# A change to a kernel

A Trainium2 kernel in Tile for eight cores. Each change is traced through the code before it is run; then its result is given, and at the end why.

## The inputs

From the reference program:

~~~python
D_MODEL = 1024
BATCH = 1
SEQ = 512
DEPTH = 2
HG_HEADS = 4
HG_DIM = 64
HG_WIDTH = HG_HEADS * HG_DIM
HG_CHUNK = 64
ATT_HEADS = 4
ATT_DIM = 64
ATT_WIDTH = ATT_HEADS * ATT_DIM
IDX_HEADS = 8
IDX_DIM = 64
TOPK_MAX = 256
Q_BLOCK = 128
ROPE_THETA = 10000.0
SSM_HEADS = 8
SSM_HEADDIM = 64
SSM_WIDTH = SSM_HEADS * SSM_HEADDIM
SSM_GROUPS = 2
SSM_STATE = 128
SSM_CONV = 4
SSM_CHUNK = 128
CONV_CH = SSM_WIDTH + 2 * SSM_GROUPS * SSM_STATE
MIX_WIDTH = HG_WIDTH + ATT_WIDTH + SSM_WIDTH
IN_SPLITS = (HG_WIDTH, HG_WIDTH, HG_WIDTH, HG_WIDTH,
             ATT_WIDTH, ATT_DIM, ATT_DIM, IDX_HEADS * IDX_DIM, IDX_DIM, IDX_HEADS,
             SSM_WIDTH, CONV_CH, SSM_HEADS)
IN_WIDTH = (4 * HG_WIDTH + ATT_WIDTH + 2 * ATT_DIM + IDX_HEADS * IDX_DIM + IDX_DIM + IDX_HEADS
            + SSM_WIDTH + CONV_CH + SSM_HEADS)
D_FF = 2816
EPS = 1e-6
NEG_BIG = -1e30
kernel_name = "hybrid_hgrn2_dsa_ssd_macaron_adaln"
~~~

The reference program's inputs, by name, type and shape, before any split over the cores:

~~~text
x: bfloat16 [1, 512, 1024]
c: bfloat16 [1, 1024]
w_ada: bfloat16 [2, 1024, 9216]
b_ada: bfloat16 [2, 9216]
norm_g: bfloat16 [2, 3, 1024]
w_ffn_gu: bfloat16 [2, 2, 1024, 5632]
w_ffn_down: bfloat16 [2, 2, 2816, 1024]
w_in: bfloat16 [2, 1024, 3536]
w_out: bfloat16 [2, 1024, 1024]
lb_logits: bfloat16 [2, 256]
hg_norm_g: bfloat16 [2, 256]
idx_k_norm_g: bfloat16 [2, 64]
idx_k_norm_b: bfloat16 [2, 64]
conv_w: bfloat16 [2, 4, 1024]
conv_b: bfloat16 [2, 1024]
dt_bias: bfloat16 [2, 8]
a_log: bfloat16 [2, 8]
d_skip: bfloat16 [2, 8]
ssm_norm_g: bfloat16 [2, 512]
final_norm_g: bfloat16 [1024]
~~~

## The kernel

This version passes the check below. Parts that the changes do not touch are left out, as marked.

~~~python
import numpy as np
import ml_dtypes
import concourse.bass as bass
from concourse import mybir
BF = mybir.dt.bfloat16
F32 = mybir.dt.float32
U16 = mybir.dt.uint16
AF = mybir.ActivationFunctionType
OP = mybir.AluOpType
AX = mybir.AxisListType
ET = mybir.EngineType
D = 1024
NT = 512
R = 8
TO = 64
DFF = 2816
FL = 352
MT = ((0, 128), (128, 128), (256, 96))
EPS = 1e-6
NEG = -1e30
NIT = 8
STOP = 9
LEVELS = (64, 32, 16, 8, 4, 2, 1)
GRP = [list(range(8))]
def input_shard_spec():
    m = ("core_a", "core_b", "hbm")
    return {
        "x": (None, m, None),
        "c": (None, m),
        "w_ada": (None, m, None),
        "w_ffn_down": (None, None, m, None),
    }
def _consts():
# ... lines 34 to 36 left out
    def add(name, a):
        nonlocal off
        full = np.zeros((128, a.shape[1]), np.float32)
        full[: a.shape[0]] = a
        cols[name] = (off, a.shape[1])
        parts.append(full)
        off += a.shape[1]
    i128 = np.eye(128, dtype=np.float32)
    add("ident", i128)
    add("o1024", np.full((128, 128), 1.0 / 1024, np.float32))
    rot = np.zeros((128, 128), np.float32)
# ... lines 48 to 63 left out
    t = np.arange(128)[None, :]
    add("tones", np.concatenate([(s <= t).astype(np.float32), np.ones((128, 384), np.float32)], 1))
    add("dneg", np.where(s <= t, 0.0, NEG).astype(np.float32))
    dup = np.zeros((64, 128), np.float32)
# ... lines 68 to 70 left out
    add("i2", np.tile(np.eye(64, dtype=np.float32), (2, 2)))
# ... lines 72 to 95 left out
    rope = np.stack([np.tile(np.cos(ang), (4, 1)), np.tile(np.sin(ang), (4, 1))], 1).astype(np.float32)
# ... lines 97 to 100 left out
def kernel(tc, ins, outs):
    nc = tc.nc
    V, S, P, T, Q = nc.vector, nc.scalar, nc.gpsimd, nc.tensor, nc.sync
# ... lines 104 to 114 left out
    with es, nc.allow_non_contiguous_dma("small loads"), nc.allow_low_precision("bf16 activations"):
        K = es.enter_context(tc.sbuf_pool(name="keep", bufs=1))
        W = es.enter_context(tc.sbuf_pool(name="wts", bufs=1))
        B2 = es.enter_context(tc.sbuf_pool(name="work2", bufs=2))
        B1 = es.enter_context(tc.sbuf_pool(name="work1", bufs=1))
        PS = es.enter_context(tc.psum_pool(name="ps", bufs=4))
        PSS = es.enter_context(tc.psum_pool(name="pss", bufs=1))
        PSN = es.enter_context(tc.psum_pool(name="psn", bufs=1))
        PS2 = es.enter_context(tc.psum_pool(name="ps2", bufs=1))
        def psum(shape=None, dt=F32):
            t = PS.tile([128, 512], F32, name="pst", tag="pst")
            return t
        gate = {"on": None}
        def ldma(out, in_):
            i = nc.sync.dma_start(out=out, in_=in_)
            if gate["on"] is not None:
                tc.add_manual_dep(
                    i.ins,
                    gate["on"].ins.name,
                    mybir.DependencyInfo(mybir.DependencyClass.Sync, mybir.DependencyReason.DATA),
                    reason="keeps the queue free for the exchanges",
                )
            return i
        xr = B1.tile([64, D], BF, name="xr", tag="t3")
        ldma(out=xr[:], in_=ins["x"][0, :, :])
        nfirst = 256
        cb = K.tile([128, cols["gt"][0] + 128], BF, name="cblob")
        ldma(out=cb[:, 0:nfirst], in_=d_blob[:, 0:nfirst])
        crow = K.tile([128, 1], BF, name="crow")
        ldma(out=crow[:], in_=ins["c"][0, :].unsqueeze(1))
        def load_ada(l, j):
            wa = B2.tile([128, 3072], BF, name="wada")
            ldma(out=wa[:], in_=ins["w_ada"][l, :, j * 3072 : (j + 1) * 3072])
            return wa
        wa0 = [load_ada(0, 0)]
        def C(name):
            if name == "triu":
                return C("tones")[:, 0:128]
            if name == "ones":
                return C("tones")[:, 128:256]
            o, n = cols[name]
            return cb[:, o : o + n]
        ident = C("ident")
        def load_gu(l, i):
            gu = B2.tile([128, 8, 2 * FL], BF, name="gu")
            src = ins["w_ffn_gu"][l, i].rearrange("(kt p) n -> p kt n", p=128)
            ldma(out=gu[:, :, 0:FL], in_=src[:, :, bass.ds(pid * FL, FL)])
            ldma(out=gu[:, :, FL : 2 * FL], in_=src[:, :, bass.ds(pid * FL + DFF, FL)])
            return gu
        def load_dn(l, i):
            dn = B2.tile([128, 3, D], BF, name="dn")
            sd = ins["w_ffn_down"][l, i]
            ldma(out=dn[:, 0:2, :], in_=sd[0:256, :].rearrange("(m p) n -> p m n", p=128))
            ldma(out=dn[0:96, 2, :], in_=sd[256:352, :])
            return dn
        def load_ffn(l, i):
            gu = load_gu(l, i)
            return gu, load_dn(l, i)
        def load_mix(l):
            w = ins["w_in"][l].rearrange("(kt p) n -> p kt n", p=128)
            wF = W.tile([128, 8, 640], BF, name="wF")
            wT = W.tile([128, 8, 98], BF, name="wT")
            wO = W.tile([128, 8, 1032], BF, name="wO")
            def ld(dst, o, n):
                ldma(out=dst, in_=w[:, :, bass.ds(o, n)])
# ... lines 180 to 192 left out
        def load_mix2(l):
            ld, wF, wO = mixrest[l]
            ld(wF[:, :, 256:320], pid * 64 + 2504, 64)
            ld(wF[:, :, 320:384], pid * 64 + 1992, 64)
            ld(wF[:, :, 384:512], gr * 128 + 3016, 128)
            ld(wF[:, :, 512:640], gr * 128 + 3272, 128)
            ld(wO[:, :, 776:1032], 768, 256)
        def load_out(l):
            woh = W.tile([96, 8, D], BF, name="woh")
            woa = W.tile([128, 2, D], BF, name="woa")
            wo = ins["w_out"][l]
            ldma(out=woh[64:96, :, :], in_=wo[0:256, :].rearrange("(r p) n -> p r n", p=32))
            ldma(out=woh[0:64, :, :], in_=wo[512:1024, :].rearrange("(r p) n -> p r n", p=64))
            ldma(out=woa[:], in_=wo[256:512, :].rearrange("(a p) n -> p a n", p=128))
            return woh, woa
        ffw = {}
        gu00 = load_gu(0, 0)
        st1 = K.tile([128, 128], BF, name="st1")
        ldma(out=st1[0:48, :], in_=ins["norm_g"].rearrange("l i (t p) -> (l i t) p", p=128))
        ldma(out=st1[48:56, :], in_=ins["final_norm_g"].rearrange("(t p) -> t p", p=128))
        stb = K.tile([72, 2, 128], BF, name="stb")
        ldma(out=stb[:], in_=ins["b_ada"].rearrange("l (t p) -> t l p", p=128))
        onesf = K.tile([128, 1], F32, name="onesf")
        V.memset(onesf[:], 1.0)
        ini = K.tile([128, 2], F32, name="ini")
        bisc = K.tile([128, NIT, 3], F32, name="bisc")
        for hf in range(2):
            rows = slice(64 * hf, 64 * hf + 64)
            for e in range(2):
                kv = 2 * e + hf + 1
                V.memset(ini[rows, e : e + 1], kv / 5.0)
                for it in range(NIT):
                    w0 = 0.2 ** (it + 1)
                    if e == 0:
                        P.memset(bisc[rows, it, 0:1], w0)
                    P.memset(bisc[rows, it, e + 1 : e + 2], kv * (w0 if it == NIT - 1 else w0 - w0 / 5))
        dgs = [K.tile([128, 4, 128], BF, name=f"dg{j}") for j in range(3)]
        dskd = K.tile([64, 64], BF, name="dskd")
        identf = K.tile([64, 64], F32, name="identf")
        V.tensor_copy(identf[:], ident[0:64, 0:64])
        epsc = K.tile([128, 1], F32, name="epsc")
        V.memset(epsc[:], EPS)
        def bc(ap, n):
            return ap.unsqueeze(2).to_broadcast([ap.shape[0], ap.shape[1], n])
        phase = {"set": None, "pre": None, "users": []}
        def dep(frm, to):
            tc.add_manual_dep(
                frm.ins, to.ins.name, mybir.DependencyInfo(mybir.DependencyClass.NoSync, mybir.DependencyReason.DATA), reason="act table"
            )
        def table(name):
            old = phase["users"]
            pre = S.preload_act_table_set(name)
            for u in old:
                dep(pre, u)
            phase.update(set=name, pre=pre, users=[])
        SETS = {
            AF.Exp: "natural_log_exp_and_others",
            AF.Ln: "natural_log_exp_and_others",
            AF.Silu: "silu_and_others",
        }
        def act(out, in_, func, **kw):
            need = SETS.get(func)
            if need is not None:
                assert phase["set"] == need, (func, phase["set"])
            i = S.activation(out, in_, func, **kw)
            if need is not None:
                dep(i, phase["pre"])
                phase["users"].append(i)
            return i
        EXPSET = "natural_log_exp_and_others"
        SILUSET = "silu_and_others"
        def rsqrt(ps, parts, n, tag):
            t = B1.tile([128, n], F32, name=tag)
            act(t[parts, :], ps, AF.Ln, bias=epsc[parts, :])
            act(t[parts, :], t[parts, :], AF.Exp, scale=-0.5)
            return t
        xT = K.tile([128, 8, TO], F32, name="xT")
        lastpe = [None]
        def keep_warm(n):
            p = PS2.tile([128, 1024], F32, name="ps2")
            for k in range(n):
                dep(T.matmul(p[:, 0:512], ident, C("tones"), start=True, stop=True), lastpe[0])
        def rstd_of_x():
            sq = B1.tile([128, 8, TO], BF, name="sq")
            for hf in range(2):
                act(sq[:, 4 * hf : 4 * hf + 4, :], xT[:, 4 * hf : 4 * hf + 4, :], AF.Square)
            ps = psum()
            for d in range(8):
                lastpe[0] = T.matmul(ps[:, 0:TO], C("o1024"), sq[:, d, :], start=d == 0, stop=d == 7)
            return rsqrt(ps[:, 0:TO], slice(0, 128), TO, "rsx")
        def allgather(mine, name, shape, dt):
            every = B1.tile([128, 8] + shape, dt, name=name)
            pat = "R p " + " ".join("abc"[: len(shape)])
            pat = pat + " -> S p R " + " ".join("abc"[: len(shape)])
            with tc.collective(replica_groups=GRP, shared_outs=[every[:]], sems=1) as cc:
                (rv,) = cc.sems
                n = cc.remote_dma_broadcast_einops(every[:], mine, remote_sem=rv, repeat=pat)
                cc.wait_inc(rv, n, acquire=[every[:]])
            return every
        class Pair:
            def __init__(self, shape, dt, names, repeat=None, rearrange=None, tiles=None):
                self.dst = tiles or [B1.tile(shape, dt, name=nm) for nm in names]
                self.kw = dict(repeat=repeat) if repeat else dict(rearrange=rearrange)
            def __enter__(self):
                self.blk = tc.collective(replica_groups=GRP, shared_outs=[t[:] for t in self.dst], sems=2)
                self.cc = self.blk.__enter__()
                self.sems = list(self.cc.sems)
                self.n = []
                return self
            def send(self, k, src):
                self.n.append(self.cc.remote_dma_broadcast_einops(self.dst[k][:], src, remote_sem=self.sems[k], **self.kw))
            def wait(self, k):
                self.cc.wait_inc(self.sems[k], self.n[k], acquire=[self.dst[k][:]])
            def __exit__(self, *a):
                if a[0] is None:
                    self.wait(0)
                    self.wait(1)
                return self.blk.__exit__(*a)
        AGP = "R p a b -> S p R a b"
        def alltoall(src, name, parts, f, dt):
            dst = B1.tile([parts, 8, f], dt, name=name)
            with tc.collective(replica_groups=GRP, shared_outs=[dst[:]], sems=1) as cc:
                (rv,) = cc.sems
                n = cc.remote_dma_broadcast_einops(dst[:], src[:], remote_sem=rv, rearrange="R p S f -> S p R f")
                cc.wait_inc(rv, n, acquire=[dst[:]])
            return dst
        class Behind:
            def __init__(self, eng, cur, key):
                self.eng, self.cur, self.key = eng, cur, key
            def __getattr__(self, name):
                f = getattr(self.eng, name)
                def g(*a, **k):
                    r_ = f(*a, **k)
                    if self.key in self.cur:
                        dep(r_, self.cur[self.key])
                    return r_
                return g
        table(EXPSET)
        sc_ = K.tile([128, 1], BF, name="silc")
        ce = K.tile([128, 2], F32, name="ce")
        act(ce[:, 0:1], crow[:], AF.Exp, scale=-1.0)
        V.tensor_scalar_add(ce[:, 1:2], ce[:, 0:1], 1.0)
        V.reciprocal(ce[:, 0:1], ce[:, 1:2])
        V.tensor_mul(sc_[:], ce[:, 0:1], crow[:])
        mod = K.tile([128, 2, 72], F32, name="mod")
        def ada_mv(l, wa, tag):
            n = 24 * len(wa)
            ps = psum()
            for j in range(n):
                T.matmul(ps[:, j : j + 1], wa[j // 24][:, (j % 24) * 128 : (j % 24 + 1) * 128], sc_[:], start=True, stop=True)
            pm = B1.tile([128, n], F32, name="pm" + tag)
            V.tensor_copy(pm[:], ps[:, 0:n])
            return allgather(pm[:], "evm" + tag, [n], F32)
        def ada_fin(l, ev, j0, n):
            red = V.tensor_reduce(mod[:, l, j0 : j0 + n], ev[:].rearrange("p r j -> p j r"), AX.X, OP.add)
            V.tensor_add(mod[:, l, j0 : j0 + n], mod[:, l, j0 : j0 + n], bada[:, l, j0 : j0 + n])
            return red
        evm0 = ada_mv(0, wa0[0:1], "a")
        ps = PS.tile([128, 1024], BF, name="pstb", tag="pst")
        for d in range(8):
            T.transpose(ps[:, d * TO : d * TO + TO], xr[:, d * 128 : (d + 1) * 128], ident[0:64, 0:64])
        V.tensor_copy(xT[:].rearrange("p d t -> p (d t)"), ps[:, 0:512])
        r0 = rstd_of_x()
        hx = B2.tile([128, 8, TO], BF, name="hown")
        with Pair([128, 8, 4, TO], BF, ("every0", "every1"), repeat=AGP) as pr_:
            for hf in range(2):
                ds_ = slice(4 * hf, 4 * hf + 4)
                V.tensor_mul(hx[:, ds_, :], xT[:, ds_, :], r0[:].unsqueeze(1).to_broadcast([128, 4, TO]))
                pr_.send(hf, hx[:, ds_, :])
        ev0 = pr_.dst
        ps = PS.tile([128, 1024], BF, name="pstb", tag="pst")
        T.transpose(ps[:, 0:56], st1[0:56, :], ident[0:56, 0:56])
        ng = K.tile([128, 56], F32, name="ng")
        V.tensor_copy(ng[:], ps[:, 0:56])
        bada = K.tile([128, 2, 72], F32, name="bada")
        for l in range(2):
            ps = PS.tile([128, 1024], BF, name="pstb", tag="pst")
            T.transpose(ps[:, 0:72], stb[:, l, :], ident[0:72, 0:72])
            V.tensor_copy(bada[:, l, :], ps[:, 0:72])
        Am = K.tile([128, 2, 3, 8], F32, name="Am")
        Gm = K.tile([128, 2, 3, 8], F32, name="Gm")
        def modprep(l, i):
            scl = mod[:, l, 24 * i + 8 : 24 * i + 16]
            V.scalar_tensor_tensor(Am[:, l, i, :], scl, 1.0, ng[:, (l * 3 + i) * 8 : (l * 3 + i) * 8 + 8], OP.add, OP.mult)
            V.tensor_scalar_mul(Gm[:, l, i, :], mod[:, l, 24 * i + 16 : 24 * i + 24], 1.0 if i == 1 else 0.5)
        gate["on"] = ada_fin(0, evm0, 0, 24)
        modprep(0, 0)
        st2 = K.tile([32, 2, 128], BF, name="st2")
        V.memset(st2[:], 0.0)
        hs = K.tile([1, 2, 3], BF, name="hs")
        lbrow = K.tile([1, 2, 64], BF, name="lbrow")
        smalls = [
            (lbrow[:], ins["lb_logits"][:, bass.ds(hd * 64, 64)].unsqueeze(0)),
            (st2[0:8, :, 0:64], ins["ssm_norm_g"].rearrange("l (r p) -> r l p", p=64)),
            (st2[0:8, :, 64:96], ins["hg_norm_g"].rearrange("l (r p) -> r l p", p=32)),
            (st2[25:26, :, 64:128], ins["idx_k_norm_g"][:, :].unsqueeze(0)),
            (st2[26:27, :, 64:128], ins["idx_k_norm_b"][:, :].unsqueeze(0)),
        ]
        for j, (o, n) in enumerate(((pid * 64, 64), (gr * 128 + 512, 128), (gr * 128 + 768, 128))):
            smalls.append((st2[8 + 5 * j : 12 + 5 * j, :, 0:n], ins["conv_w"].rearrange("l k c -> k l c")[:, :, bass.ds(o, n)]))
            smalls.append((st2[12 + 5 * j : 13 + 5 * j, :, 0:n], ins["conv_b"][:, :].unsqueeze(0)[:, :, bass.ds(o, n)]))
        for j, nm in enumerate(("dt_bias", "a_log", "d_skip")):
            smalls.append((hs[:, :, j : j + 1], ins[nm][:, bass.ds(pid, 1)].unsqueeze(0)))
        def some(n):
            for _ in range(min(n, len(smalls))):
                o_, i_ = smalls.pop(0)
                ldma(out=o_, in_=i_)
        ffw[0, 0] = (gu00, load_dn(0, 0))
        some(3)
        wa0.append(load_ada(0, 1))
        some(4)
        wa0.append(load_ada(0, 2))
        some(3)
        ldma(out=cb[:, nfirst:], in_=d_blob[:, nfirst:])
        some(2)
        ropo = K.tile([128, 2, TO], F32, name="ropo")
# ... lines 409 to 411 left out
        rope = K.tile([128, 2, NT], F32, name="rope")
        ldma(out=rope[:], in_=d_rope[:, :, :])
        some(9)
        mk = K.tile([128, 5, 128], U16, name="mk")
        clt = K.tile([128, 8, 128], BF, name="clt")
        cneg = K.tile([64, NT], BF, name="cneg")
        def load_consts():
            ldma(out=cneg[:], in_=d_cneg[bass.ds(pid * TO, TO), :])
            ldma(out=clt[:], in_=d_cl[:, :, :])
            ldma(out=mk[:], in_=d_masks[:, :, :])
        prm = K.tile([128, 2, 32], F32, name="prm")
        hsb = K.tile([128, 2, 3], F32, name="hsb")
        lbr = K.tile([128, 2, 256], F32, name="lbr")
        lbt = K.tile([128, 64], F32, name="lbt")
        def params(si):
            for l in range(2):
                ps = PS.tile([128, 1024], BF, name="pstb", tag="pst")
                dep(T.transpose(ps[:, 0:32], st2[:, l, :], ident[0:32, 0:32]), si)
                V.tensor_copy(prm[:, l, :], ps[:, 0:32])
                ps = psum()
                T.matmul(ps[:, 0:3], C("ones")[0:1, :], hs[:, l, :], start=True, stop=True)
                V.tensor_copy(hsb[:, l, :], ps[:, 0:3])
                act(hsb[:, l, 1:2], hsb[:, l, 1:2], AF.Exp)
                V.tensor_scalar_mul(hsb[:, l, 1:2], hsb[:, l, 1:2], -1.0)
            ps = psum()
            T.matmul(ps[:, 0:128], C("ones")[0:1, :], lbrow[:].rearrange("p a b -> p (a b)"), start=True, stop=True)
            V.tensor_copy(lbt[:], ps[:, 64:128])
            V.tensor_sub(lbt[:], ps[:, 0:64], lbt[:])
# ... lines 440 to 446 left out
        def norm_h(l, i):
            xa = B1.tile([128, 8, TO], F32, name="xa", tag="t1")
            xb = B1.tile([128, 8, TO], F32, name="xb", tag="t2")
            h = B2.tile([128, 8, TO], BF, name="hown")
# ... lines 451 to 453 left out
            r = rstd_of_x()
            keep_warm(4 if i == 1 else 10)
            with Pair([128, 8, 4, TO], BF, ("every0", "every1"), repeat=AGP) as pr_:
                for hf, q_ in enumerate(hs_):
# ... lines 458 to 464 left out
        def ffn(l, i, ev, mid=None, wait=None):
            gu, dn = ffw[l, i]
            table(SILUSET)
            actv = B1.tile([128, 3, NT], BF, name="act", tag="actv")
            p2 = PS2.tile([128, 1024], F32, name="ps2")
            pp = [[psum()[:], psum()[:]], [psum()[:], psum()[:]], [p2[:, 0:512], p2[:, 512:1024]]]
            for kt in range(8):
                for m, (mo, mw) in enumerate(MT):
                    for g in range(2):
                        T.matmul(
                            pp[m][g][0:mw, :].rearrange("p (r j) -> p r j", r=8),
                            gu[:, kt, g * FL + mo : g * FL + mo + mw],
                            ev[kt // 4][:, :, kt % 4, :],
                            start=kt == 0,
                            stop=kt == 7,
                        )
            for m, (mo, mw) in enumerate(MT):
                sg = B2.tile([128, NT], BF, name="sg")
                si = act(sg[0:mw, :], pp[m][0][0:mw, :], AF.Silu)
                V.tensor_mul(actv[0:mw, m, :], sg[0:mw, :], pp[m][1][0:mw, :])
            table(EXPSET)
            if mid is not None:
                mid(si)
            snd = B1.tile([128, 2, 8, 4, TO], BF, name="snd", tag="big")
            with Pair([128, 8, 256], BF, ("rc0", "rc1"), rearrange="R p S f -> S p R f") as pr_:
                for d in range(8):
                    pd = psum()
                    for m, (mo, mw) in enumerate(MT):
                        T.matmul(pd[:], dn[0:mw, m, d * 128 : (d + 1) * 128], actv[0:mw, m, :], start=m == 0, stop=m == 2)
                    src = pd[:].rearrange("p (s j) -> p s j", s=8)
                    gs = Gm[:, l, 2 * i, d : d + 1]
                    if d % 2 == 0:
                        V.tensor_scalar_mul(snd[:, d // 4, :, d % 4, :], src, gs)
                    else:
                        act(snd[:, d // 4, :, d % 4, :], src, AF.Identity, scale=gs)
                    if d % 4 == 3:
                        hf = d // 4
                        pr_.send(hf, snd[:, hf].rearrange("p s d j -> p s (d j)"))
            rcs = pr_.dst
            if wait is not None:
                wait()
            pt = psum()
            for hf in range(2):
                for r in range(8):
                    T.matmul(pt[:, 256 * hf : 256 * hf + 256], ident, rcs[hf][:, r, :], start=r == 0, stop=r == 7)
                q_ = slice(4 * hf, 4 * hf + 4)
                V.tensor_add(xT[:, q_, :], xT[:, q_, :], pt[:, 256 * hf : 256 * hf + 256].rearrange("p (d j) -> p d j", d=4))
        def prep(l):
            pr = prm[:, l, :]
            for j, np_ in enumerate((64, 128, 128)):
                for k in range(4):
                    P.tensor_scalar_mul(dgs[j][0:np_, k, 0:np_], ident[0:np_, 0:np_], pr[0:np_, 8 + 5 * j + k : 9 + 5 * j + k])
            P.tensor_scalar_mul(dskd[:], ident[0:64, 0:64], hsb[0:64, l, 2:3])
        def mixer(l, h, ev, early_loads, late_loads):
            wF, wT, wO = mixw[l]
            pr = prm[:, l, :]
            pqi = psum()
            for j in range(6):
                for kt in range(8):
                    T.matmul(pqi[:, j * 64 : j * 64 + 64], wO[:, kt, j * 128 : j * 128 + 128], h[:, kt, :], start=kt == 0, stop=kt == 7)
            pw = psum()
            wiv = wO[:, :, 768:776].rearrange("p k (m b r) -> p k b r m", b=2, r=2)
            for b in range(2):
                for kt in range(8):
                    T.matmul(
                        pw[64 * b : 64 * b + 64, 0:4].rearrange("p (r m) -> p r m", r=2),
                        h[:, kt, :],
                        wiv[:, kt, b, :, :],
                        start=kt == 0,
                        stop=kt == 7,
                    )
            wm = B1.tile([128, 8], F32, name="wm")
            dep(V.tensor_reduce(wm[:], wF[:, :, 192:256], AX.X, OP.add), hlast[0])
            V.tensor_scalar_mul(wm[:], wm[:], 1.0 / 64)
            wFc = B1.tile([128, 8, 128], BF, name="wFc")
            P.tensor_copy(wFc[:, :, 0:64], wF[:, :, 128:192])
            V.tensor_sub(wFc[:, :, 64:128], wF[:, :, 192:256], bc(wm[:], 64))
            qr = B1.tile([128, 6, TO], BF, name="qr")
            V.tensor_copy(qr[:].rearrange("p j t -> p (j t)"), pqi[:, 0:384])
            prq = psum()
            T.matmul(prq[:, 0:384], C("rot"), qr[:].rearrange("p j t -> p (j t)"), start=True, stop=True)
            qf = B1.tile([128, 6, TO], BF, name="qf")
            qt1 = B1.tile([128, 6, TO], F32, name="qt1", tag="t1")
            qt2 = B1.tile([128, 6, TO], F32, name="qt2", tag="t2")
            cs_ = ropo[:, 0, :].unsqueeze(1).to_broadcast([128, 6, TO])
# ... lines 550 to 553 left out
            wq = B1.tile([128, 4], F32, name="wq")
            V.tensor_copy(wq[:], pw[:, 0:4])
            dw = B1.tile([128, 4, 128], BF, name="dw")
            for a in range(4):
                P.tensor_scalar_mul(dw[:, a, :], C("i2"), wq[:, a : a + 1])
            gm = B1.tile([96, 8, TO], BF, name="gm")
            P.tensor_copy(gm[0:64, :, :], bc(pr[0:64, 0:8], TO))
            def projF(o, lo=0, hi=8, p=None, w=wF):
                if p is None:
                    p = psum()
                for kt in range(lo, hi):
                    T.matmul(
                        p[:].rearrange("p (r j) -> p r j", r=8), w[:, kt, o : o + 128], ev[kt // 4][:, :, kt % 4, :], start=kt == 0, stop=kt == 7
                    )
                return p
            xpad = B1.tile([64, NT + 4], BF, name="xpad")
            bpad = B1.tile([128, NT + 4], BF, name="bpad")
            cpad = B1.tile([128, NT + 4], BF, name="cpad")
            for t in (xpad, bpad, cpad):
                P.memset(t[:, 0:3], 0.0)
            zr = B1.tile([64, NT], BF, name="zr")
            with tc.high_priority(offset=400):
                pk = projF(0, w=wFc)
                isq = B1.tile([128, NT], BF, name="isq", tag="isq")
                act(isq[64:128, :], pk[64:128, :], AF.Square)
                kr = B1.tile([128, NT], BF, name="kr")
# ... lines 580 to 587 left out
            with tc.high_priority(offset=400):
                pvr = psum()
                T.matmul(pvr[64:128, :], C("o64")[64:128, :], isq[64:128, :], start=True, stop=True)
                irs = rsqrt(pvr[64:128, :], slice(64, 128), NT, "irt")
                iy = B1.tile([128, NT], F32, name="iy", tag="t3")
# ... lines 593 to 595 left out
            ff = B1.tile([64, NT], F32, name="ff")
            qh = B1.tile([128, 256], BF, name="qh")
# ... lines 598 to 603 left out
            with tc.high_priority(offset=400):
                prk = psum()
                T.matmul(prk[:], C("rot"), kr[:], start=True, stop=True)
                kt1 = B1.tile([128, NT], F32, name="kt1", tag="t1")
                kt2 = B1.tile([128, NT], F32, name="kt2", tag="t2")
                kf = B1.tile([128, NT], BF, name="kf")
# ... lines 610 to 612 left out
            with tc.high_priority(offset=400):
                pkw = psum()
                T.matmul(pkw[:], C("swp"), kf[:], start=True, stop=True)
                kf2 = B1.tile([128, NT], BF, name="kf2")
                S.copy(kf2[:], pkw[:])
            big = B1.tile([128, 4096], BF, name="mixbig", tag="big")
            rl = big[:, 0:2048].rearrange("p (a t) -> p a t", a=4)
            pscr = PSS.tile([128, 512], F32, name="pscr", tag="pscr")
            with tc.high_priority(offset=400):
                for r in (1, 0):
                    rows = slice(64 * r, 64 * r + 64)
                    src = kf if r == 1 else kf2
                    for m in range(2):
                        a = 2 * r + m
                        p = psum()
                        for b in range(2):
                            T.matmul(p[64 * b : 64 * b + 64, :], qf[rows, 2 + 2 * m + b, :], src[rows, :], start=True, stop=True)
                        if m == 0:
                            lastr = act(rl[:, a, :], p[:], AF.Relu)
                        else:
                            V.tensor_relu(rl[:, a, :], p[:])
                for n, a in enumerate((2, 3, 0, 1)):
                    T.matmul(pscr[:], dw[:, a, :], rl[:, a, :], start=n == 0, stop=n == 3, skip_group_check=True)
                lohi = B1.tile([128, 2], F32, name="lohi")
                V.tensor_reduce(lohi[:, 0:1], pscr[:], AX.X, OP.min)
                V.tensor_reduce(lohi[:, 1:2], pscr[:], AX.X, OP.max)
                T.matmul(pscr[:], C("dup")[0:64, :], cneg[:], start=False, stop=True, skip_group_check=True)
                ssb = B1.tile([128, NT], F32, name="ssb", tag="t3")
                S.copy(ssb[:], pscr[:])
                rng = B1.tile([128, 1], F32, name="rng")
                V.tensor_sub(rng[:], lohi[:, 1:2], lohi[:, 0:1])
                stp = B1.tile([128, NIT, 3], F32, name="stp")
                V.tensor_scalar_mul(stp[:], bisc[:], rng[:])
                t0 = B1.tile([128, 2], F32, name="t00")
                V.tensor_scalar(t0[:], ini[:], rng[:], lohi[:, 0:1], OP.mult, OP.add)
            thr = B1.tile([128, 1], F32, name="thr")
            msend = B1.tile([96, 8, TO], BF, name="msend")
            pna = PSN.tile([128, 512], F32, name="pna", tag="pn")
            pnb = PSS.tile([128, 512], F32, name="pnb", tag="pscr")
            t0b = B1.tile([128, 2], F32, name="t0b")
            P.tensor_sub(t0b[:], t0[:], stp[:, 0, 1:3])
            cur = {}
            def crit():
                ta, tb = t0[:, 0:1], t0[:, 1:2]
                bs = t0b
                for it in range(NIT):
                    jk = B2.tile([128, NT], BF, name="jk")
                    jk2 = B1.tile([128, NT], BF, name="jk2")
                    cna = B2.tile([128, 1], F32, name="cna")
                    cnb = B2.tile([128, 1], F32, name="cnb")
                    cur["s"] = act(jk[:], ssb[:], AF.Sign, bias=ta, scale=-1.0, accum_out=cna[:])
                    cur["v"] = V.tensor_scalar(jk2[:], ssb[:], tb, None, OP.is_ge, OP.add, accum_out=cnb[:])
                    ia = B2.tile([128, 1], BF, name="ia")
                    P.tensor_scalar(ia[:], cna[:], 256.5, None, OP.is_le)
                    ib = B2.tile([128, 1], BF, name="ib")
                    P.tensor_scalar(ib[:], cnb[:], 127.5, None, OP.is_ge)
                    for p_ in (pna, pnb):
                        T.matmul(p_[:, it : it + 1], C("i2"), ia[:], start=True, stop=False)
                        cur["t"] = T.matmul(p_[:, it : it + 1], C("i2"), ib[:], start=False, stop=True)
                    if it == NIT - 1:
                        V.scalar_tensor_tensor(thr[:], pnb[:, it : it + 1], stp[:, it, 0:1], bs[:, 0:1], OP.mult, OP.add)
                    else:
                        t2a = B2.tile([128, 1], F32, name="t2a")
                        t2b = B2.tile([128, 1], F32, name="t2b")
# ... lines 677 to 679 left out
                        bs = B2.tile([128, 2], F32, name="bs")
# ... lines 681 to 683 left out
                ngm = B1.tile([128, NT], BF, name="ngm")
                pa = [
                    PSS.tile([128, 512], F32, name="pa0", tag="pscr"),
                    PSN.tile([128, 512], F32, name="pa1", tag="pn"),
                ]
                for r in range(2):
                    src = kf if r == 0 else kf2
                    for b in range(2):
                        T.matmul(
                            pa[r][64 * b : 64 * b + 64, :],
                            qf[64 * r : 64 * r + 64, b, :],
                            src[64 * r : 64 * r + 64, :],
                            start=True,
                            stop=False,
                            skip_group_check=True,
                        )
                V.tensor_scalar(ngm[:], ssb[:], thr[:], NEG, OP.is_lt, OP.mult)
                mx = B1.tile([128, 2], F32, name="mx")
                rs = B1.tile([128, 2], F32, name="rs")
                ri = B1.tile([128, 2], F32, name="ri")
                pe = big[:, 2048:3072].rearrange("p (a t) -> p a t", a=2)
                dri = B1.tile([128, 2, 128], BF, name="dri")
                for a in range(2):
                    T.matmul(pa[a][:], ident, ngm[:], start=False, stop=True, skip_group_check=True)
                    V.tensor_reduce(mx[:, a : a + 1], pa[a][:], AX.X, OP.max)
                    V.tensor_scalar_mul(mx[:, a : a + 1], mx[:, a : a + 1], -0.125)
# ... lines 710 to 712 left out
                for a in range(2):
                    V.reciprocal(ri[:, a : a + 1], rs[:, a : a + 1])
                    V.tensor_scalar_mul(dri[:, a, :], ident, ri[:, a : a + 1])
                    pt = psum()
                    for j in range(4):
                        T.matmul(pt[:, j * 128 : j * 128 + 128], pe[:, a, j * 128 : j * 128 + 128], dri[:, a, :], start=True, stop=True)
                    if a == 0:
                        S.copy(pT[:, a, :, :].rearrange("p j t -> p (j t)"), pt[:])
                    else:
                        V.tensor_copy(pT[:, a, :, :].rearrange("p j t -> p (j t)"), pt[:])
                    yield
                pav = psum()
# ... lines 725 to 736 left out
            mixa = B1.tile([128, 2, TO], BF, name="mixa")
            hv = B1.tile([128, 4, 32], BF, name="hv")
            av = B1.tile([128, 4, 64], BF, name="av")
            dtr = B1.tile([128, 4], F32, name="dtr")
            sz = B1.tile([64, NT], BF, name="sz")
            fx = []
            def actx(*a, **k):
                r_ = act(*a, **k)
                if "s" in cur:
                    dep(r_, cur["s"])
                return r_
            VX, SX, TX = Behind(V, cur, "v"), Behind(S, cur, "s"), Behind(T, cur, "t")
# ... lines 749 to 764 left out
            def early():
# ... lines 766 to 771 left out
                sgt = B1.tile([96, 8, TO], BF, name="sgt")
# ... lines 773 to 787 left out
                table(SILUSET)
                dep(phase["pre"], lastr)
                actx(sz[:], zr[:], AF.Silu)
                actx(sgt[64:96, :, :], sgt[64:96, :, :], AF.Silu)
                for j, np_ in enumerate((64, 128, 128)):
                    f = B1.tile([np_, NT], BF, name=f"fx{j}")
# ... lines 794 to 798 left out
            dts = B1.tile([128, 4], F32, name="dts")
            ms = B1.tile([128, 1280], BF, name="ms")
            mo = (0, 512, 896, 1152, 1280)
            def ssm_a():
                t1 = B1.tile([128, 4], F32, name="t1s")
                t2 = B1.tile([128, 4], F32, name="t2s")
# ... lines 805 to 808 left out
                dta = B1.tile([128, 4], F32, name="dta")
                VX.tensor_scalar_mul(dta[:], dts[:], hsb[:, l, 1:2])
                dh = B1.tile([128, 2, 4], BF, name="dh")
# ... lines 812 to 816 left out
                for j in range(4):
                    for a in range(2):
                        TX.matmul(
                            pcs[:, 128 * j : NT],
                            dh[:, a, j : j + 1].to_broadcast([128, 128]),
                            C("tones")[:, 0 : NT - 128 * j],
                            start=j == 0 and a == 0,
                            stop=j == 3 and a == 1,
                            skip_group_check=True,
                        )
                for a in range(2):
                    TX.matmul(pcc[:, 0:4], C("triu"), dh[:, a, :], start=a == 0, stop=False, skip_group_check=True)
                for a in range(2):
                    for j in range(3):
                        TX.matmul(
# ... lines 832 to 835 left out
                            stop=a == 1 and j == 2,
                            skip_group_check=True,
                        )
                yield
                ncs = B1.tile([128, 4], F32, name="ncs")
                VX.tensor_scalar_mul(ncs[:], pcc[:, 0:4], -1.0)
                dgm = B1.tile([128, 4, 128], F32, name="dgm", tag="t1")
# ... lines 843 to 852 left out
            def ssm_b():
                xs, bm, cm = fx
                pxt = PS.tile([128, 1024], BF, name="pstb", tag="pst")
                for j in range(4):
                    TX.transpose(pxt[:, j * 64 : j * 64 + 64], xs[:, j * 128 : j * 128 + 128], ident[0:64, 0:64])
                xdt = B1.tile([128, 4, 64], BF, name="xdt")
                VX.tensor_mul(xdt[:], pxt[:, 0:256].rearrange("p (j d) -> p j d", j=4), bc(dts[:], 64))
                for j in range(4):
                    p = psum()
                    TX.matmul(p[:, 128 * j : NT], bm[:, 128 * j : 128 * j + 128], cm[:, 128 * j : NT], start=True, stop=True)
                    mj = ms[:, mo[j] : mo[j + 1]]
                    VX.tensor_mul(mj, p[:, 128 * j : NT], mj)
                    if j != 2:
                        yield
                py = psum()
                TX.matmul(py[0:64, :], dskd[:], xs[:], start=True, stop=False, skip_group_check=True)
                for j in range(4):
                    TX.matmul(py[0:64, 128 * j : NT], xdt[:, j, :], ms[:, mo[j] : mo[j + 1]], start=False, stop=j == 3, skip_group_check=True)
                VX.tensor_mul(msend[0:64, :, :].rearrange("p s j -> p (s j)"), py[0:64, :], sz[:])
                yield
            def hgrn():
# ... lines 874 to 877 left out
                u = B1.tile([128, 256], F32, name="hu")
# ... lines 879 to 881 left out
                ls = B1.tile([128, 256], F32, name="hls")
                VX.scalar_tensor_tensor(ls[:], fl, 0.0, u[:], OP.min, OP.subtract)
                kl = B1.tile([128, 256], F32, name="hkl")
                VX.tensor_sub(kl[:], ls[:], fl)
                yield
                kT = B1.tile([128, 4, 64], BF, name="hkT")
                kT2 = kT[:].rearrange("p b k -> p (b k)")
                lh = B1.tile([128, 2, 256], BF, name="hlh")
                if l == 0:
# ... lines 891 to 893 left out
                    VX.scalar_tensor_tensor(lh[:, 1, :], ls[:], fmin, lh[:, 0, :], OP.max, OP.subtract)
                else:
                    lf = u
                    actx(kl[:], kl[:], AF.Exp)
# ... lines 898 to 907 left out
                pkt = PS.tile([128, 1024], BF, name="pstb", tag="pst")
                for b in range(4):
                    r0_ = 64 * (b // 2)
                    TX.transpose(pkt[r0_ : r0_ + 64, (b % 2) * 128 : (b % 2) * 128 + 128], kT[:, b, :], ident)
                yield
                kh = B1.tile([128, 256], BF, name="hkh")
                VX.tensor_copy(kh[:], pkt[:, 0:256])
                yield
                ee = B1.tile([128, 2, 8, 128], BF, name="hee", tag="rc0")
                qq = B1.tile([128, 2, 8, 128], BF, name="hqq", tag="rc1")
                kk = B1.tile([128, 2, 7, 128], BF, name="hkk", tag="actv")
                for c in range(2):
                    pD = PS2.tile([128, 1024], F32, name="ps2")
# ... lines 921 to 936 left out
                s4 = B1.tile([128, 4, 128], BF, name="s4")
# ... lines 938 to 953 left out
                ebe = B1.tile([128, 256], BF, name="ebe")
                actx(ebe[:], pbe[:, 0:256], AF.Exp)
                eto = B1.tile([128, 2], F32, name="eto")
                actx(eto[:], pbe[:, 257:259], AF.Exp)
                ke = B1.tile([128, 4, 64], BF, name="ke")
# ... lines 959 to 961 left out
                for h2 in range(2):
                    for b in range(3):
                        TX.matmul(pst3[64 * h2 : 64 * h2 + 64, b * 32 : b * 32 + 32], ke[:, b, :], hv[:, b, :], start=True, stop=True)
                yield
                sst = B1.tile([128, 3, 32], F32, name="sst")
                VX.tensor_copy(sst[:].rearrange("p a b -> p (a b)"), pst3[:, 0:96])
                Hb = B1.tile([128, 3, 32], BF, name="Hb")
                H2 = B1.tile([128, 32], F32, name="H2")
# ... lines 970 to 973 left out
                pdg = B1.tile([128, 256], BF, name="pdg")
                VX.tensor_mul(pdg[:], kh[:], qh[:])
                for c in range(2):
                    TX.matmul(pst3[:, 128 + 2 * c : 130 + 2 * c], pdg[:, c * 128 : c * 128 + 128], C("hsel"), start=True, stop=True)
                hvd = B1.tile([128, 4, 32], BF, name="hvd")
                VX.tensor_mul(
# ... lines 980 to 984 left out
                for n2 in range(3):
                    p = PS2.tile([128, 1024], F32, name="ps2")
                    nm = 2 if n2 < 2 else 1
                    for a in range(2):
                        rows = slice(64 * a, 64 * a + 64)
                        for m in range(nm):
                            n = 2 * n2 + m
                            for c in range(2):
                                o0 = a * 512 + m * 256 + c * 128
                                if n == 0:
                                    TX.matmul(p[:, o0 : o0 + 128], kk[rows, c, 2, :], qq[rows, c, 2, :], start=True, stop=True)
                                    for lv, (M, offs) in enumerate(((64, (0,)), (32, (0, 64)))):
                                        for o in offs:
                                            TX.matmul(
                                                p[o : o + M, o0 + o + M : o0 + o + 2 * M],
                                                kk[rows, c, lv, o : o + M],
                                                qq[rows, c, lv, o + M : o + 2 * M],
                                                start=True,
                                                stop=True,
                                                tile_position=(64 * a, o),
                                            )
                                else:
                                    TX.matmul(p[:, o0 : o0 + 128], kk[rows, c, n + 2, :], qq[rows, c, n + 2, :], start=True, stop=True)
                    pv4 = p[:].rearrange("p (a m x) -> p a m x", a=2, m=2)
                    for m in range(nm):
# ... lines 1010 to 1017 left out
                for i in range(4):
                    a, c = i // 2, i % 2
                    mm = [(hv[:, i, :], s4[:, i, :]), (hvd[:, i, :], ident)]
                    if i > 0:
                        mm.append((Hb[64 * a : 64 * a + 64, i - 1, :], qq[64 * a : 64 * a + 64, c, 7, :]))
# ... lines 1023 to 1029 left out
            def step(w):
                g_ = live.get(w)
                if g_ is None:
                    return False
                with tc.high_priority(offset={"c": 600, "h": 300}.get(w, 0)):
                    try:
                        next(g_)
                        return True
                    except StopIteration:
                        live[w] = None
                        return False
# ... lines 1041 to 1058 left out
            msq = B1.tile([96, 8, TO], BF, name="msq", tag="isq")
            act(msq[:], mrc[:], AF.Square)
            mg = B1.tile([96, 8, TO], BF, name="mg")
# ... lines 1062 to 1068 left out
            for hh in range(4):
                for k in range(2):
                    lastpe[0] = T.matmul(pst_[64:96, hh * 64 : hh * 64 + 64], sl[0:96, 64:96], msq[:, 2 * hh + k, :], start=k == 0, stop=k == 1)
            keep_warm(5)
            mr = rsqrt(pst_[0:96, 0:256], slice(0, 96), 256, "mrt")[0:96, :].rearrange("p (h t) -> p h t", h=4)
            m2 = B1.tile([96, 4, 2, TO], BF, name="m2")
# ... lines 1075 to 1077 left out
            pos = [
                PSN.tile([128, 512], F32, name="pout0", tag="pn"),
                PSS.tile([128, 512], F32, name="pout1", tag="pscr"),
            ]
            rt = B1.tile([128, 8, TO], F32, name="rtmp", tag="t3")
            for hf in range(2):
# ... lines 1084 to 1100 left out
                V.tensor_add(xT[:, q_, :], xT[:, q_, :], rt[:, q_, :])
        for l in range(2 if STOP > 3 else 1):
            if l == 0:
                ev = ev0
                for d in range(8):
                    evd = ev[d // 4][:, :, d % 4, :]
                    if d % 3 == 2:
                        act(evd, evd, AF.Identity, scale=Am[:, 0, 0, d : d + 1], bias=mod[:, 0, d : d + 1])
                    else:
                        V.tensor_scalar(evd, evd, Am[:, 0, 0, d : d + 1], mod[:, 0, d : d + 1], OP.mult, OP.add)
            else:
                _, ev = norm_h(l, 0)
            evs = {}
            def wait0():
                evs["b"] = ada_mv(0, wa0[1:3], "")
            def mid0(si):
                params(si)
                prep(0)
            ffn(l, 0, ev, mid0 if l == 0 else None, wait0 if l == 0 else None)
            if l == 0:
                ada_fin(0, evs["b"], 24, 48)
                modprep(0, 1)
                modprep(0, 2)
            else:
                prep(1)
            if STOP == 1:
# ... lines 1127 to 1129 left out
            def early_loads():
                ffw[l, 1] = load_ffn(l, 1)
                if l == 0:
                    wa1.append(load_ada(1, 0))
                    wa1.append(load_ada(1, 1))
            def late_loads():
                if l == 0:
                    ev1 = ada_mv(1, wa1, "")
                    ada_fin(1, ev1, 0, 48)
                    modprep(1, 0)
                    modprep(1, 1)
                    mixw[1] = load_mix(1)
                    load_mix2(1)
                    ffw[1, 0] = load_ffn(1, 0)
                    wa1.append(load_ada(1, 2))
            def wait1():
                evs["c"] = ada_mv(1, wa1[2:3], "a")
# ... lines 1147 to 1149 left out
            _, ev = norm_h(l, 2)
            ffn(l, 1, ev, None, wait1 if l == 0 else None)
            if l == 0:
                ada_fin(1, evs["c"], 48, 24)
                modprep(1, 2)
        xf = B1.tile([128, 8, TO], F32, name="xa", tag="t1")
        xo = B2.tile([128, 8, TO], BF, name="hown")
        for hf in range(2):
# ... lines 1158 to 1161 left out
        evf = [B1.tile([64, 8, 512], BF, name="evf0", tag="big"), B2.tile([64, 8, 512], BF, name="evf1", tag="gu")]
        with Pair(None, None, None, repeat="R p a -> S p R a", tiles=evf) as pr_:
            for hf in range(2):
                q_ = slice(4 * hf, 4 * hf + 4)
                V.tensor_mul(xo[:, q_, :], xf[:, q_, :], r[:].unsqueeze(1).to_broadcast([128, 4, TO]))
                pf_ = PS.tile([128, 1024], BF, name="pstb", tag="pst")
                for d in range(4):
                    T.transpose(pf_[0:64, d * 128 : d * 128 + 128], xo[:, 4 * hf + d, :], ident)
                fin = B1.tile([64, 512], BF, name=f"fin{hf}", tag=f"rc{hf}")
                if hf == 0:
                    S.copy(fin[:], pf_[0:64, 0:512])
                else:
                    V.tensor_copy(fin[:], pf_[0:64, 0:512])
                pr_.send(hf, fin[:])
        for hf in range(2):
            (Q if hf == 0 else S).dma_start(out=ov[hf], in_=evf[hf][:])
~~~

## The check

Each version is built for the chip and then run in the instruction-level simulator with its race detector on. The run must end, and the outputs must be finite and agree with the reference within bounds. A version can fail by a data race, a semaphore race, a deadlock, NaN or inf, wrong values, a read of memory that it has not written, or a refusal by the build. The simulator fills memory that was never written with NaN and refuses most reads of bytes that still belong to an earlier tile. Tile gives a tile its slot at its first write; tiles of one tag take their slots in the order in which the code first writes them, while other ready work may be reordered; a deadlock over slots is found when the kernel is built.

## Change 1, to the kernel above

~~~diff
--- before.py
+++ after.py
@@ -353,6 +353,7 @@
             T.transpose(ps[:, d * TO : d * TO + TO], xr[:, d * 128 : (d + 1) * 128], ident[0:64, 0:64])
         V.tensor_copy(xT[:].rearrange("p d t -> p (d t)"), ps[:, 0:512])
         r0 = rstd_of_x()
+        keep_warm(9)
         hx = B2.tile([128, 8, TO], BF, name="hown")
         with Pair([128, 8, 4, TO], BF, ("every0", "every1"), repeat=AGP) as pr_:
             for hf in range(2):
@@ -506,7 +507,9 @@
             pt = psum()
             for hf in range(2):
                 for r in range(8):
-                    T.matmul(pt[:, 256 * hf : 256 * hf + 256], ident, rcs[hf][:, r, :], start=r == 0, stop=r == 7)
+                    lastpe[0] = T.matmul(pt[:, 256 * hf : 256 * hf + 256], ident, rcs[hf][:, r, :], start=r == 0, stop=r == 7)
+                if hf == 0:
+                    keep_warm(3)
                 q_ = slice(4 * hf, 4 * hf + 4)
                 V.tensor_add(xT[:, q_, :], xT[:, q_, :], pt[:, 256 * hf : 256 * hf + 256].rearrange("p (d j) -> p d j", d=4))
         def prep(l):
~~~

### Trace

1. The diff has three edits in two hunks.
 - Hunk 1 adds `keep_warm(9)` after `r0 = rstd_of_x()` in the start-up code. It touches PSUM name `ps2` (pool `PS2`, one buffer), `C("tones")`, `ident` and `lastpe[0]`.
 - Hunk 2, first edit, stores each identity-sum matmul of `ffn` in `lastpe[0]`.
 - Hunk 2, second edit, adds `keep_warm(3)` after the `hf == 0` sum, using the same `ps2` name and the same operands.

2. Hunk 1, shapes and PSUM. `keep_warm` makes `p = PS2.tile([128, 1024], F32, name="ps2")`, which is 4096 bytes a partition, or two banks. The pools hold 4 + 1 + 1 + 2 = 8 banks, and the call adds no new tag. Each matmul writes `p[:, 0:512]`, 512 fp32 = 2048 bytes, exactly one bank. `ident` is [128,128] bf16. `tones` is 128 + 384 = 512 columns, so N = 512 is legal. Trips k = 0, 4 and 8 all write the same bank with `start=True, stop=True`; each overwrites, and the Trainium skill's PSUM page says matmul writes land in issue order. Nothing reads `p`.

3. Hunk 1, the dependency. `dep(T.matmul(...), lastpe[0])` needs `lastpe[0]` not to be None. `rstd_of_x` sets it for d = 0..7, the last being the `C("o1024")` matmul with `stop=d == 7`. So the edge goes to an earlier TensorE instruction, and no cycle arises.

4. Hunk 1, the source bytes. Question: who has written `C("tones")` by this point? `C` returns `cb[:, o : o + n]`. The `add` function advances `off` by the width: "ident" takes 128 columns, "o1024" another 128, and "tones" is added afterwards. Parts of `_consts` are left out, but both 128-wide additions stand before "tones" and offsets only grow, so with blob columns laid from 0, "tones" begins at column 256 or later.

5. The writes of `cb` in program order before the call: `nfirst = 256` and `ldma(out=cb[:, 0:nfirst], in_=d_blob[:, 0:nfirst])`. This covers columns 0..255, meaning `ident` and `o1024` only. Every printed use up to the call fits inside that: the `identf` copy and the `xr` transposes use `ident`, and `rstd_of_x` uses `o1024`. The rest comes from `ldma(out=cb[:, nfirst:], in_=d_blob[:, nfirst:])`, written after `gate["on"] = ada_fin(0, evm0, 0, 24)`, after `load_dn(0, 0)`, and after the first `some(...)` calls. All of that stands below the new line.

6. Could scheduling bring that load ahead of the read? The read is traced first and the write second, so Tile records a write-after-read: the DMA must wait for the nine matmuls, not the reverse. The load also carries a Sync dependency on `ada_fin`'s reduction. `cb` is a single tile of pool `keep` with its slot already given at the first partial write, so no other data was put into columns 256 onward under that name. Thus the first new matmul, k = 0, streams 512 columns of never-written SBUF on any schedule, and k = 8 does the same.

7. Does the result matter? Products of NaN fill land in `ps2`, which nothing reads; in `ffn`, `p2` then starts its groups with `start=kt == 0`, which overwrites. So the outputs need not carry the NaN, but the fault lies in the read itself, which the check counts as a failure. The same products are also NaN on the way, a secondary description of the same event.

8. Hunk 2. In `ffn(0, 0)` the call comes after the second `cb` load in program order, so `tones` has a writer by then. The `ps2` slot: `p2` was last read by the m = 2 `Silu` and `V.tensor_mul`; these precede the `actv`-based matmuls, so the slot frees without needing `keep_warm`. At `hf == 0`, r = 7 the stored matmul ends the first 256-column group of `pt`. The three fillers go to another bank. The `hf == 1` group then starts on columns 256..511; its `start` clears the bank's bits, but the first group is finished and its data stays. This hunk closes.

9. Weighing. Hunk 2 shows no fault, and hunk 1's shapes, banks and edges are sound. The certain fault is the start-up read of `C("tones")` at columns not below 256, while only `cb[:, 0:256]` has been loaded. It is met before the first exchange of activations is needed by any layer. The forecast is a failure on a read of unwritten memory, with NaN on the way as the nearest alternative label.

Verdict before the run: it reads memory that it has not written, or goes out of bounds (chance of passing: 4 in 100).

### Result

The version read memory that it had not written, or went out of bounds.

~~~text
concourse.bass_interp.WorkerFailure: Worker process crashed during simulation: 1 (exit code 1), 2 (exit code 1), 3 (exit code 1), 4 (exit code 1), 5 (exit code 1), 6 (exit code 1), 7 (exit code 1), 8 (exit code 1)
Worker 1 raised RuntimeError: Attempt to read data for sbuf tensor cblob_122 (id: 7) accessed memory that's uninitialized
(The other workers' errors are in this exception's `raised`, and on stderr.)
~~~

## Trying a fix

Step 5 of the trace found this fault. The message names `cblob`, the tile `cb`: `keep_warm(9)` streams `C("tones")`, which begins at column 256 or later, while only `cb[:, 0:256]` is loaded. The start-up fillers need a 512-column operand already written, and `wa0[0]` is one without enlarging the first load.

~~~diff
--- before.py
+++ after.py
@@ -269,8 +269,8 @@
         xT = K.tile([128, 8, TO], F32, name="xT")
         lastpe = [None]
-        def keep_warm(n):
+        def keep_warm(n, mv=None):
             p = PS2.tile([128, 1024], F32, name="ps2")
             for k in range(n):
-                dep(T.matmul(p[:, 0:512], ident, C("tones"), start=True, stop=True), lastpe[0])
+                dep(T.matmul(p[:, 0:512], ident, C("tones") if mv is None else mv, start=True, stop=True), lastpe[0])
         def rstd_of_x():
             sq = B1.tile([128, 8, TO], BF, name="sq")
@@ -354,5 +354,5 @@
         V.tensor_copy(xT[:].rearrange("p d t -> p (d t)"), ps[:, 0:512])
         r0 = rstd_of_x()
-        keep_warm(9)
+        keep_warm(9, wa0[0][:, 0:512])
         hx = B2.tile([128, 8, TO], BF, name="hown")
         with Pair([128, 8, 4, TO], BF, ("every0", "every1"), repeat=AGP) as pr_:
~~~

`load_ada(0, 0)` writes all 3072 columns of `wa0[0]` above the call, and `ada_mv` already reads it, so the fillers meet written bf16 bytes at N = 512. The tile gains nine readers, and `load_ada(0, 2)`, the third tile of the two `wada` buffers, must wait for them; they wait on nothing later, so no cycle forms. The later calls keep `C("tones")`, fully loaded by then. The remaining risk is a hidden fault in the `ffn` fillers, which looks small. Chance of passing: 93 in 100.

The patched version passed the check.

The run confirms that the start-up read now meets written bytes, and that both hunks pass together; the patched version was not run on a chip. The patch cures the fault. All nine fillers keep 512 columns, so no part of the change is given up; the cost is that `load_ada(0, 2)` must also wait for them before it reuses that buffer. The `ffn` fillers passed only in company with the start-up ones, and no run tested that hunk alone.

## Why change 1 failed

The simulator's rule decides the case: a plain matmul's read of bytes never written is refused, whatever becomes of the product. Tile follows the order of the code for conflicting accesses, so a load written below a read of the same bytes cannot supply it. Before the change, the printed start-up reads of `cb` stayed inside its first load.

On a chip the stale bytes would likely do no harm. The products go to `ps2`, which nothing printed reads before `ffn` restarts both banks with `start=kt == 0`. By the Trainium skill's PSUM page, a first matmul clears the bits and overwrites, so old values, NaN included, are dropped. No run shows this.

The trace in hindsight. The forecast was right, and steps 4 to 6 decided it. Step 4 rested partly on left-out lines of `_consts` for the layout of the blob; the message settles that doubt. Step 7's NaN on the way did not show in the run, since the read was refused first. Step 8's clearance of the `ffn` filler fits the patched version, where that call still streams `C("tones")` and passes.

To carry over. When a read, a filler's included, is moved or added earlier in a kernel, check that every column its operands read has been written by a line above it, especially where a constant tile is loaded in two parts.
